# A change to a kernel

A Trainium2 kernel in raw Bass. Each change is traced through the code before it is run; then its result is given, and at the end why.

## The inputs

From the reference program:

~~~python
D_MODEL = 1024
BATCH = 1
SEQ = 256
DEPTH = 2
GRID_W = 64
CTX_LEN = 256
N_MIXERS = 2
N_HEADS = 16
HEAD_DIM = D_MODEL // N_HEADS
NA_KH = 8
NA_KW = 16
NA_QCB = NA_KW
NA_KCB = 2 * NA_KW
WA_KV_HEADS = 4
WA_GROUPS = N_HEADS // WA_KV_HEADS
WA_WINDOW = 128
WA_BLOCK = 128
D_FF = 2816
FFN_RES = 0.5
ROPE_BASE = 10000.0
N_MOD = 9
ALPHA = (2 * DEPTH) ** 0.25
BETA = (8 * DEPTH) ** -0.25
LN_EPS = 1e-5
NEG_INF = -1e30
N_NA_LAYERS = (DEPTH + 1) // 2
N_WA_LAYERS = DEPTH // 2
SGU_HEADS = 4
SGU_HEAD_DIM = 64
SGU_W = SGU_HEADS * SGU_HEAD_DIM
CHUNK = 128
FNET_GROUPS = 4
FNET_GROUP_DIM = 64
FNET_W = FNET_GROUPS * FNET_GROUP_DIM
MLA_HEADS = 4
QK_NOPE_DIM = 128
QK_ROPE_DIM = 64
QK_DIM = QK_NOPE_DIM + QK_ROPE_DIM
V_DIM = 128
Q_LORA = 256
KV_LORA = 128
MLA_W = MLA_HEADS * V_DIM
Q_BLOCK = 128
ROPE_THETA = 10000.0
OFF_U = 0
OFF_V = OFF_U + SGU_W
OFF_F = OFF_V + SGU_W
OFF_Q = OFF_F + FNET_W
OFF_KV = OFF_Q + Q_LORA
OFF_KR = OFF_KV + KV_LORA
N_EXPERTS = 16
EPS = 1e-6
def setup_inputs(seed=0):
    out = dict(first_inputs(seed))
    for name, value in second_inputs(seed + 1).items():
        if name != "x":
            out[name + "_2"] = value
    return out
def setup_inputs(seed=0):
    import zlib
    import numpy as np
    out = dict(_drawn_inputs(seed))
    spreads = {}
    factors = {'ctx': 3.528,
     'b_mod': 7.356,
     'na_rpb': 8.0,
     'wa_sinks': 8.0,
     'ctx_2': 3.392,
     'b_ada_2': 4.233,
     'sgu_norm_2': 8.0,
     'b_sgu_2': 8.0,
     'q_lora_norm_2': 8.0,
     'kv_lora_norm_2': 8.0,
     'q_norm_2': 8.0,
     'k_norm_2': 8.0}
    for name, (base, spread) in spreads.items():
        noise = np.random.default_rng([zlib.crc32(name.encode()), seed]).standard_normal(out[name].shape)
        drawn = base * np.exp(spread * noise) if base else spread * noise
        out[name] = __import__('jax').numpy.asarray(drawn.astype(out[name].dtype))
    for name, factor in factors.items():
        out[name] = (out[name] * factor).astype(out[name].dtype)
    return out
~~~

## The kernel

This version passes the check below. Parts that the changes do not touch are left out, as marked.

~~~python
# ... lines 1 to 4 stand in the diff
from concourse import mybir
F32 = mybir.dt.float32
F32R = mybir.dt.float32r
ALU = mybir.AluOpType
ACT = mybir.ActivationFunctionType
AXX = mybir.AxisListType.X
ds = bass.ds
P = 128
D = 1024
KD = D // P
S = 256
C = 256
T = S + C
LAT, CTX = slice(0, S), slice(S, T)
GROUPS = (LAT, CTX)
NORM_BANKS = (4, 6)
DEPTH = 2
FF = 2816
FT = FF // P
HALVES = ((0, 12), (12, 10))
GRID_W = 64
ROWS = S // GRID_W
HEADS = 16
HD = 64
NA_KH, NA_KW = 8, 16
RPB_PAD = 48
RPB_W = 2 * NA_KW - 1 + 2 * RPB_PAD
ALPHA = float((2 * DEPTH) ** 0.25)
LN_EPS, RMS_EPS = 1e-5, 1e-6
NEG = -1e30
RING = 4
AHEAD = 3
MOD_RING = 4
MOD_COLS = 1024
FIRST_BLOCKS = 2
RIDERS = (
    ((("w_mod", 0, 2, 2, 2, 2), ("w_ada_2", 1, 3, 1, 1, 1)), (("w_mod", 0, 6, 1, 2, 4),),
     (("w_mod", 0, 4, 2, 2, 2), ("w_ada_2", 1, 4, 1, 1, 1)), (("w_mod", 0, 7, 1, 2, 4),)),
    ((("w_mod", 0, 8, 1, 2, 2), ("w_mod", 1, 0, 1, 2, 2), ("w_mod", 1, 7, 1, 1, 1)), (("w_mod", 1, 3, 1, 2, 2), ("w_mod", 1, 5, 1, 1, 2)),
     (("w_mod", 1, 1, 2, 2, 2), ("w_ada_2", 1, 2, 1, 1, 1)), (("w_mod", 1, 4, 1, 2, 4),)),
    ((("w_ada_2", 1, 0, 2, 2, 2), ("w_mod", 1, 8, 1, 1, 1)), (("w_ada_2", 0, 3, 1, 2, 2), ("w_mod", 1, 6, 1, 1, 2)),
     (("w_ada_2", 0, 0, 2, 2, 2), ("w_ada_2", 1, 5, 1, 1, 1)), (("w_ada_2", 0, 4, 1, 2, 4),)),
# ... lines 47 to 53 left out
RING_SLOTS = tuple(tuple(2 * r + e for r in ring for e in range(2)) for ring in ((5, 6, 0, 1, 2, 3, 4), (7, 5, 6, 0, 1, 2, 3, 4)))
EXPERT_UNIT = 2048
# ... lines 56 to 62 left out
    at, out = 0, {}
# ... lines 64 to 74 left out
        at, w = lay[name]
# ... lines 76 to 125 left out
for _i, _tile in enumerate(VEC_TILES):
# ... lines 127 to 130 left out
class Counts:
    def __init__(self, sems, start=()):
        self.sems, self.n, self.var, self.last = sems, dict(start), {}, None
    def sem(self, key):
        return self.sems[key.split(":")[0]]
    def value(self, key, more=0):
        return self.n.get(key, 0) + self.var.get(key, 0) + more
    def next(self, key, k=1):
        self.n[key] = self.n.get(key, 0) + k
        return self.sem(key), self.value(key)
    def peek(self, key, more=0):
        return self.sem(key), self.value(key, more)
    def filled(self, b):
        return self.sems[f"bank_ready{b}"], self.value(f"bank_read{b}")
# ... lines 145 to 153 left out
        before = dict(self.n)
# ... lines 155 to 167 left out
SEMS = (
# ... lines 169 to 183 left out
    + [f"expert_full{r}" for r in range(len(RING_SLOTS[1]))]
# ... lines 185 to 190 left out
def ffn_loops(riders):
    yield "up", 0, 0, 1, 1, None
    for half, (_, nf) in enumerate(HALVES):
        for kind, first, last, ridden in (("up", 1 - half, nf // 2, riders[2 * half]), ("down", 0, KD // 2, riders[2 * half + 1])):
# ... lines 195 to 200 left out
N_LOADS = DEPTH + 4 + 2 + 1 + 1 + 6 + 4
def build(nc, a, out):
# ... lines 203 to 205 left out
    def at(name, shape, dt, offset):
        return nc.alloc_sbuf_tensor_at(name, shape, dt, offset=offset)
# ... lines 208 to 213 left out
    ring_at = top[0]
# ... lines 215 to 220 left out
    big = top[0]
# ... lines 222 to 230 left out
    eps_ln, eps_rms, eps_eps = small[:, 61:62], small[:, 62:63], small[:, 63:64]
    sinks, nsinks = small[:, 8:24], small[:, 24:40]
    KB = 1024
    hsum = tmp[:, 3, :]
    vrow = at("vrow", [P, 4, P], F32, big)
    xtok = at("xtok", [P, 4, D], F32, big + 2 * KB)
    hhi = at("hhi", [P, 12, T], F32R, big)
    hlo = at("hlo", [P, 12, T], F32R, big + 24 * KB)
    hm = at("hm", [P, KD, T], F32, big + 48 * KB)
    mrow = at("mrow", [P, MOD_COLS // 4], F32, big + 48 * KB)
    acc = at("acc", [P, 2, MOD_COLS], F32, big + 52 * KB)
    first_row = at("first_row", [P, MOD_COLS // 4], F32, big + 34 * KB)
    ctx_in = at("ctx_in", [P, KD, T], F32, xin_at + 16 * KB)
    aohi = at("aohi", [P, KD, T], F32R, big)
    aolo = at("aolo", [P, KD, T], F32R, big + 16 * KB)
    qW = at("qW", [P, 4, S], F32, big + 32 * KB)
    kW = at("kW", [P, 2, T], F32, big + 36 * KB)
    vF = at("vF", [P, T], F32, big + 40 * KB)
    vW = at("vW", [P, 2, 4, P], F32, big + 42 * KB)
    masked = at("masked", [P, 2, T + 8], F32, big + 46 * KB)
    pTW = at("pTW", [P, 2, 4, S], F32, big + 56 * KB)
    qN = at("qN", [P, 2, T], F32, big + 32 * KB)
    kN = at("kN", [P, 2, T], F32, big + 36 * KB)
    vN = at("vN", [P, 2, 4, P], F32, big + 40 * KB)
    vT = at("vT", [P, T], F32, big + 44 * KB)
    probN = [at("probN0", [P, 2, T], F32, big + 46 * KB), tmp[:, 0:2, :]]
    pTN = [at(f"pTN{g}", [P, 2, 4 - 2 * g, S], F32, big + o * KB) for g, o in enumerate((50, 58))]
    gate_row = tables[:, lay["dft_n"][0]:lay["dft_n"][0] + D]
    outT = at("outT", [P, 2, D], F32, big)
    px = at("px", [P, 9, T], F32, big)
    vtok = at("vtok", [P, 4, 2 * P], F32, big + 8 * KB)
    fd = at("fd", [P, 4, 4 * P], F32, big + 12 * KB)
    wsT = tmp[:, 2, :].rearrange("p (h c) -> p h c", c=P)
    kr_raw = tmp[:, 3, :]
    gated = at("gated", [P, 2, 2, P], F32, big + 18 * KB)
    qn = at("qn", [P, 4, T], F32, big + 20 * KB)
    qr = at("qr", [P, 2, T], F32, big + 28 * KB)
    kn = at("kn", [P, 4, T], F32, big + 32 * KB)
    kr = at("kr", [P, 2, T], F32, big + 40 * KB)
    vt = at("vt", [P, 4, T], F32, big + 44 * KB)
    sq = at("sq", [P, 6, T], F32, big + 52 * KB)
# ... lines 272 to 279 stand in the diff
    ohw = tmp
    small_at = top[0]
    mod_ring = at("mod_ring", [P, MOD_RING, MOD_COLS], F32, small_at)
    first_mod = [at(f"first_mod{i}", [P, KD // 2, MOD_COLS], F32, o) for i, o in enumerate(
        (xin_at, xin_at + 16 * KB, small_at, big + 18 * KB))]
    assert small_at + 16 * KB <= nc.sbuf_usable_end
    probW = [at(f"probW{i}", [P, 2, T + 8], F32, o) for i, o in enumerate((big + 51 * KB, small_at))]
    bt = [at(f"bt{i}", [P, 2, 2, T], F32, small_at + 8 * KB * i) for i in range(2)]
    assert small_at + 16 * KB <= nc.sbuf_usable_end
    wuq = new("wuq", [P, 2, 768])
    wukv = new("wukv", [P, D])
    wsgu = new("wsgu", [P, 4, P])
    bsgu = new("bsgu", [P, 2, P])
    wr = new("wr", [P, KD, N_EXP])
    st = at("st", [P, N_EXP // 2, S], F32, small_at)
    aff = new("aff", [P, 4, 2 * N_EXP])
    top8 = new("top8", [P, 8])
    wr_scaled = new("wr_scaled", [P, 2, KD, 2 * N_EXP])
    spread_cols = new("spread_cols", [P, KD, 4, KD])
    gains = new("gains", [P, 4, KD])
    shifted = new("shifted", [P, 2, N_EXP])
    tok_stat = new("tok_stat", [P, 4, 4])
    oh = at("oh", [P, 4, N_EXP, CAP], F32R, small_at)
    ysb = at("ysb", [P, D], F32, small_at + 8 * KB)
    hid = wr_scaled.rearrange("p g k e -> p (g k e)")
    hid_at = tables_at + 4 * lay["wa_mask"][0]
    hidT = at("hidT", [P, 4, P], F32, hid_at)
    sg = at("sg", [P, D_EXP], F32, hid_at + 2 * KB)
    def tab(name, *cols):
        at0, w = lay[name]
        return tables[:, at0:at0 + w] if not cols else tables[:, at0 + cols[0]:at0 + cols[1]]
    def v(name, i=0, n=None):
        tile, row, cnt = VEC[name]
        return vec[:, tile, row + i:row + i + (cnt - i if n is None else n)]
    MOD_IN = (0, 1, 0, 2)
    def mcol(m, j, k, g):
        return mod[:, MOD_IN[m], j * KD + k, g:g + 1]
    SHIFT1, SCALE1, GATE1, SHIFT2, SCALE2, GATE2, SHIFT3, SCALE3, GATE3 = range(9)
    with ExitStack() as ctx:
        s = {name: ctx.enter_context(nc.semaphore(name)) for name in SEMS}
        bank = [ctx.enter_context(nc.psum_tensor(f"bank{b}", [P, T], F32)) for b in range(8)]
# ... lines 321 to 326 left out
        def coming_products(n):
            if n < 3:
                return range(8 * n, 8 * n + 8)
            at0 = 24 + 6 * (n - 3)
            return range(at0, min(at0 + 6, 24 * (KD - 1)))
        def tiles_done(n):
            return [i // KD % 3 for i in coming_products(n) if i % KD == KD - 1]
        def mirrored(x):
            v = x.rearrange("p (r c) -> p r c", c=GRID_W)
            steps = [list(d) for d in v.ap]
            steps[2][0] = -steps[2][0]
            return bass.AP(v.tensor, v.offset + GRID_W - 1, steps)
        WA_STEPS = 16
        WA_COMING = {-1: ("q", 2, 0, KD), 0: ("q", 3, 0, KD), 1: ("k", 1, 0, KD // 2), 2: ("k", 1, KD // 2, KD), 3: ("q", 4, 0, KD),
                     4: ("q", 5, 0, KD), 6: ("v", 1, 0, KD // 2), 7: ("v", 1, KD // 2, KD), 8: ("q", 6, 0, KD), 9: ("q", 7, 0, KD)}
        WA_TURNS = {0: (0, "q", 2), 2: (1, "q", 3), 3: (1, "k", 1), 4: (0, "q", 4), 5: (0, "q", 5), 8: (0, "v", 1), 9: (0, "q", 6), 10: (1, "q", 7)}
        ROPED = [("k", 0), ("q", 0), ("q", 1)] + [x[1:] for _, x in sorted(WA_TURNS.items()) if x[1] != "v"]
        NA_BEGUN = {27: [(0, k) for k in range(5)], 28: [(0, 5)] + [(1, k) for k in range(3)], 29: [(1, k) for k in range(3, 6)] + [(0, 6)],
                    30: [(1, 6)] + [(2, k) for k in range(3)], 31: [(2, k) for k in range(3, 7)]}
        WA_BEGUN = {10: [(0, k) for k in (0, 2, 1, 3)], 11: [(1, k) for k in (0, 2, 1, 3)], 12: [(2, k) for k in (0, 2, 1, 3)],
                    13: [(0, 4), (0, 6)], 14: [(1, 4), (1, 6)], 15: [(2, 4), (2, 6)]}
        MLA_BEGUN = ({3: [(0, 2), (0, 3)], 4: [(1, 2), (1, 3)], 5: [(0, 0), (0, 1)], 6: [(1, 0), (1, 1), (0, 4)], 7: [(0, 5), (1, 4), (1, 5)]},
                     {1: [(0, 2), (0, 3)], 2: [(1, 2), (1, 3), (0, 0), (0, 1)], 3: [(1, 0), (1, 1), (0, 4), (0, 5), (1, 4), (1, 5)]})
        MLA_SPLIT = ((3, 5), (1, 2))
        WA_LOADS = [1, 1, 1, 2, 2] + [2 if WA_COMING[n_][0] == "q" else 1 for n_ in sorted(WA_COMING) if WA_COMING[n_][3] == KD]
        def two_heads(j):
            first = j // 4 * 8 + j % 4
            return first, first + 5 - 2 * (j % 2)
        def outputs(x, j):
            tile = j // 4 * 4 + j % 4 // 2
            return x[:, tile:tile + 3:2, LAT]
        def roped(kind, j):
            return kW[:, j, LAT] if kind == "k" else qW[:, j % 4, :]
        IN_ORDER = (8, 6, 7, 9, 4, 5, 2, 3, 0, 1)
        def mla_steps(ctx_too):
            for pair in range(MLA_HEADS // 2):
                for g in range(2 if ctx_too else 1):
                    for tt in range(2):
                        yield pair, g, tt, 4 - 2 * g, tt == 1 and g == int(ctx_too)
        def gather_bank(g, k, groups):
            return 4 + k % 2 + 2 * g if groups == 2 else 4 + k % 4
# ... lines 368 to 387 stand in the diff
            if kind == "up":
                return [(s["up_used"], done)]
            lat = 2 * (l * PAIRS + p) + part + 1
            return [(s[f"down_used{i}"], lat), (s[f"down_used{2 + i}"], lat)]
        @block.sync
        def _(sp):
            n = Counts(s)
            unit_no = [0]
            def unit(src, width):
                slot = unit_no[0] % RING
                unit_no[0] += 1
                sp.wait_ge(*n.next("split_ready"))
                kt, cols = src.shape[1], src.shape[2]
                dst = raw[:, slot, 0:kt * cols].rearrange("p (k c) -> p k c", k=kt)
                sp.dma_start(dst, src).then_inc(s[f"raw_full{slot}"], 16)
            def up_down(w_in, w_out, riders, after_three=None):
                wi = w_in.rearrange("(k p) n -> p k n", p=P)
                wo = w_out.rearrange("(k p) n -> p k n", p=P)
                for kind, half, start, times, reps, rider in ffn_loops(riders):
                    f0, nf = HALVES[half]
                    with n.loop(sp, times, dict(split_ready=4 * reps)) as i:
                        for u in range(4 * reps):
                            rep, q = u // 4, u % 4
                            if after_three and q == 3:
                                after_three()
                                after_three = None
                            if kind == "up":
                                f, part = q // 2, q % 2
                                unit(wi[:, :, ds(i * (256 * reps) + ((f0 + 2 * (start + rep) + f) * P + part * FF), P)], 1024)
                            else:
                                d, part = q // 2, q % 2
                                k0 = f0 + part * (nf // 2)
                                unit(wo[:, k0:k0 + nf // 2, ds(i * (256 * reps) + (2 * (start + rep) + d) * P, P)], nf // 2 * P)
            def columns(w, tiles):
                view = w.rearrange("(k p) n -> p k n", p=P)
                with n.loop(sp, tiles // 4, dict(split_ready=4)) as i:
                    for j in range(4):
                        unit(view[:, :, ds(i * 512 + j * P, P)], 1024)
            sp.wait_ge(*n.next("zeroed"))
            for name in ("c", "c_ctx", "c_2", "c_ctx_2"):
                tile, row, cnt = VEC[name]
                src = a[name] if name in ("c_ctx", "c_ctx_2") else a[name][0]
                sp.dma_start(vrow[row:row + cnt, tile, :], src.rearrange("(r c) -> r c", c=P)).then_inc(s["inputs_loaded"], 16)
            sp.dma_start(tables[:, 0:P], a["tables"][:, 0:P]).then_inc(s["inputs_loaded"], 16)
            first = a["w_mod"][0].rearrange("(h k p) n -> h p k n", k=KD // 2, p=P)
            def first_block(i):
                for half in range(2):
                    sp.dma_start(first_mod[2 * i + half][:, :, :], first[half][:, :, i * MOD_COLS:(i + 1) * MOD_COLS])\
                        .then_inc(s[f"mod_first{2 * i + half}"], 16)
            first_block(0)
            for g, name in enumerate(("x", "ctx")):
                sp.dma_start(xtok[:, 2 * g:2 * g + 2, :],
                             a[name][0].rearrange("(t p) d -> p t d", p=P)).then_inc(s["tokens_loaded"], 16)
            def scale_and_tables():
                at0 = lay["fold"][0]
                sp.dma_start(tables[:, at0:], a["tables"][:, at0:]).then_inc(s["fold_loaded"], 16)
                first_block(1)
                sp.dma_start(tables[:, P:at0], a["tables"][:, P:at0]).then_inc(s["tables_loaded"], 16)
            for l in range(DEPTH):
                if l == 0:
                    up_down(a["ffn_w_in"][0, 0], a["ffn_w_out"][0, 0], RIDERS[0], scale_and_tables)
                else:
                    up_down(a["ffn_w_in"][1, 0], a["ffn_w_out"][1, 0], RIDERS[2])
                if l == 0:
                    w = a["na_w_qkv"][0].rearrange("(k p) n -> p k n", p=P)
                    with n.loop(sp, 2, dict(split_ready=12)) as i:
                        for j in range(4):
                            for part in range(3):
                                unit(w[:, :, ds(i * 512 + (j * P + part * D), P)], 1024)
                    columns(a["na_w_o"][0], KD)
                else:
                    w = a["wa_w_qkv"][0].rearrange("(k p) n -> p k n", p=P)
                    def two_queries(j):
                        slot = unit_no[0] % RING
                        unit_no[0] += 1
                        sp.wait_ge(*n.next("split_ready"))
                        dst = raw[:, slot, :].rearrange("p (k c) -> p k c", k=KD)
                        for e, head in enumerate(two_heads(j)):
                            sp.dma_start(dst[:, :, e * HD:(e + 1) * HD], w[:, :, head * HD:(head + 1) * HD]).then_inc(s[f"raw_full{slot}"], 16)
                    def keys_or_values(first):
                        unit(w[:, :, D + first * P:D + (first + 1) * P], 1024)
                    keys_or_values(0)
                    keys_or_values(2)
                    two_queries(0)
                    two_queries(1)
                    for step_no in sorted(WA_COMING):
                        kind, j, first, _ = WA_COMING[step_no]
                        if kind == "q":
                            two_queries(j)
                        elif first == 0:
                            keys_or_values(j + 2 * (kind == "v"))
                    columns(a["wa_w_o"][0], KD)
                up_down(a["ffn_w_in"][l, 1], a["ffn_w_out"][l, 1], RIDERS[2 * l + 1])
            for l in range(DEPTH):
                w = a["w_in_2"][l].rearrange("(k p) n -> p k n", p=P)
                for j in IN_ORDER:
                    unit(a["w_kr"][l].rearrange("(k p) n -> p k n", p=P) if j == 9 else w[:, :, j * P:(j + 1) * P], 1024)
# ... lines 485 to 495 stand in the diff
                        sp.wait_ge(s["split_ready"], RING + issued)
                    elif slot == 2:
                        sp.wait_ge(s["units_done"], RING + issued)
                    if kind == "down":
# ... lines 500 to 506 stand in the diff
                            sp.wait_ge(sem, value)
            for half in range(2):
                for t, key in enumerate(("out_ready", "out_copied")):
                    sp.wait_ge(*n.next(key))
                    part = slice(half * 512, (half + 1) * 512)
                    sp.dma_start(out[0, t * P:(t + 1) * P, part], outT[:, t, part]).then_inc(s["stored"], 16)
            sp.wait_ge(*n.next("stored", 4 * 16))
        @block.tensor
        def _(pe):
            n = Counts(s, {"split_ready:use": RING, "macs_done": MACS_AHEAD})
            use_no = [0]
            pe.sem_inc(s["units_done"], RING)
            pe.sem_inc(s["row_summed"], 4)
            for b in range(8):
                pe.sem_inc(s[f"bank_read{b}"], 1)
            def acquire(b):
                pe.wait_ge(*n.next(f"bank_read{b}:free"))
            def evacuated(b):
                pe.wait_ge(*n.peek(f"bank_read{b}:free", 1))
            def passed():
                pe.sem_inc(s["pe_passed"], 1)
            def unit():
                slot = use_no[0] % RING
                use_no[0] += 1
                pe.wait_ge(*n.next("split_ready:use"))
                return slot
            def warm(b, times, width=S):
                evacuated(b)
                for _ in range(times):
                    pe.matmul(bank[b][:, 0:width], tab("ident"), tables[:, 0:width], start=True, stop=True, skip_group_check=True)
            def mod_step(b, k, weights, name="w_mod"):
                cond = conds[:, int(name == "w_ada_2")]
                four = weights.rearrange("p (j q c) -> p q j c", j=2, q=4)
                for q in range(4):
                    pe.matmul(bank[b][32 * q:32 * q + 32, 0:MOD_COLS // 4], cond[:, k, :], four[:, q],
                              start=(k == 0), stop=(k == KD - 1), skip_group_check=True).then_inc(s[f"mod_used{q}"], 1)
            def turn_row(b, row, read=None):
                for j in range(2):
                    mm = pe.matmul(bank[b][:, 8 * j:8 * j + 8], row[:, j * P:(j + 1) * P], tab("fold"), start=True, stop=True,
                                   skip_group_check=True)
                    if j == 0 and read is not None:
                        mm.then_inc(s[f"bank_ready{read}"], 1)
                mm.then_inc(s[f"bank_ready{b}"], 1)
            def first_mods():
                for i in range(FIRST_BLOCKS):
                    acquire(i)
                    for k in range(KD):
                        part = 2 * i + k // (KD // 2)
                        if k % (KD // 2) == 0:
                            pe.wait_ge(*n.next(f"mod_first{part}", 16))
                        mod_step(i, k, first_mod[part][:, k % (KD // 2), :])
# ... lines 558 to 563 left out
            def product(b, slot, kt, k0, hi, lo, cols, first, last, x_wait=False, done="units_done", w0=0):
                for k in range(kt):
                    if x_wait:
                        pe.wait_ge(*n.next("x_ready"))
                    wh, wl = (w[:, slot, (w0 + k) * P:(w0 + k + 1) * P] for w in (whi, wlo))
# ... lines 569 to 595 left out
            def first_products(banks, all_cols, before, spare, width=S):
# ... lines 597 to 601 left out
                for k in range(KD):
                    pe.wait_ge(s["x_ready"], before + k + 1)
                    for b, slot in zip(banks, slots):
                        cols = all_cols[b] if isinstance(all_cols, tuple) else all_cols
                        wh, wl = (w[:, slot, k * P:(k + 1) * P] for w in (whi, wlo))
# ... lines 607 to 616 left out
            def mean_of(g):
# ... lines 618 to 621 left out
                for j, x in enumerate(summed):
# ... lines 623 to 643 left out
            def stop_by_halves(tiles, lat_banks, ctx_banks, hi, lo, turn=None):
                slots = []
                for parts, b in zip(tiles, lat_banks):
                    acquire(b)
                    for j, (k0, kt) in enumerate(parts):
# ... lines 649 to 653 left out
                for i, (parts, b) in enumerate(zip(tiles, ctx_banks)):
                    acquire(b)
                    for j, (k0, kt) in enumerate(parts):
                        slot, last = slots[i * len(parts) + j], j == len(parts) - 1
                        if i + j == 0:
                            product(b, slot, 3, k0, hi, lo, CTX, True, False, done=None)
                            mean_of(0)
                            product(b, slot, kt - 3, k0 + 3, hi, lo, CTX, False, last, w0=3)
                        else:
                            product(b, slot, kt, k0, hi, lo, CTX, j == 0, last)
# ... lines 664 to 667 left out
            def products_by_halves(banks, lat_only=None):
                before = input_tiles(2)
                slots = []
                def tile(b, slot, g, k, last, done):
                    wh, wl = (w[:, slot, k * P:(k + 1) * P] for w in (whi, wlo))
# ... lines 673 to 682 left out
                for g in range(2):
                    for k in range(KD):
                        pe.wait_ge(s["x_ready"], before + g * KD + k + 1)
                        for j, b in enumerate(banks[:2]):
# ... lines 687 to 696 left out
            def up_down(cols, riders, new_cond=False, new_context=False, by_halves=False):
                before = None if by_halves else input_tiles()
                for kind, half, start, times, reps, rider in ffn_loops(riders):
# ... lines 700 to 702 left out
                    if new_context and (kind, half, start) == ("down", 0, 0):
# ... lines 704 to 710 left out
                    if kind == "down" and start == 0:
# ... lines 712 to 714 left out
                    used = [0, 1, 2, 3] if kind == "up" else [0, 1]
                    loop = {"split_ready:use": 4 * reps, **{f"bank_read{b}:free": reps for b in used}, **{f"bank_read{b}:free": 1 for b in [6, 7] * m},
                            **{f"mod_full{r}": 16 * m * KD // MOD_RING for r in range(MOD_RING)}, "macs_done": rider[3] * KD if on_dve else 0}
                    with n.loop(pe, times, loop):
                        if kind == "up" and half == 0 and start == 0:
# ... lines 720 to 727 left out
                            continue
                        divided = cols.stop == T and (kind, half) == ("down", 1)
                        for u in range(4 * reps):
# ... lines 731 to 743 left out
                            if kind == "up":
                                acquire(q)
                                product(q, unit(), KD, 0, xhi, xlo, cols, True, True)
                            else:
                                b, part = q // 2, q % 2
                                if part == 0:
# ... lines 750 to 752 left out
                                product(b, unit(), nf // 2, part * (nf // 2), hhi, hlo, cols, part == 0, part == 1)
# ... lines 754 to 875 left out
            def window():
# ... lines 877 to 879 left out
                def scores(n_):
                    j, tt = n_ // 2, n_ % 2
                    if tt == 0:
                        pe.wait_ge(s["q_ready"], rope0 + ROPED.index(("q", j)) + 1)
# ... lines 884 to 897 left out
                def coming(n_):
                    kind, t, k0, k1 = WA_COMING[n_]
                    b = "kvq".index(kind)
# ... lines 901 to 986 left out
            for l in range(DEPTH):
                ctx_too = l < DEPTH - 1
# ... lines 989 to 1006 left out
            def small_product(b, pairs, o=slice(0, T), rows=slice(0, P), acq=True, ready=True):
                if acq:
                    acquire(b)
                for j, (lhs, rhs) in enumerate(pairs):
# ... lines 1011 to 1013 left out
            for l in range(DEPTH):
                ctx_too = l < DEPTH - 1
# ... lines 1016 to 1088 left out
                for j, x in enumerate((qr[:, 0, LAT], qr[:, 1, LAT], kr[:, 0, LAT], kr[:, 1, LAT])):
# ... lines 1090 to 1114 left out
                def fourier(i):
                    acquire(i)
                    for g in range(len(tts) // 2):
                        for part in range(2):
                            for t in range(2):
                                mm = pe.matmul(bank[i][:, g * S:(g + 1) * S], fd[:, 2 * g + t, i * S + part * P:i * S + (part + 1) * P],
                                               tab("dft_n", (2 * part + t) * S, (2 * part + t + 1) * S),
                                               start=(part + t == 0), stop=(part + t == 2), skip_group_check=True)
                    mm.then_inc(s["mixed"], 1)
                def gate(half):
# ... lines 1125 to 1174 left out
                gate(0)
                for n_, (pair, g, tt, nk, last) in enumerate(steps):
# ... lines 1177 to 1188 left out
                    if n_ == 0 and ctx_too:
                        gate(1)
# ... lines 1191 to 1275 left out
                def gate_up(p, i, steps=range(KD)):
                    if steps.start == 0:
                        acquire(i)
                    for j in steps:
                        if j % 4 == 0:
                            names = [(kind, i, j // 4) for kind in ("gate", "up")]
                            slots = [expert_slot(l, p, name)[1] for name in names]
                            for name in names:
                                pe.wait_ge(*expert_full(l, p, name))
                        for g in range(groups if p + i == 0 else 0):
                            pe.wait_ge(*placed[g, j])
                        for part, done in enumerate(("gate_used", "up_used")):
                            mm = pe.matmul(bank[i][part * HD:part * HD + ns, :], gathered[l][:, j, 2 * p + i, 0:ns],
                                           experts[slots[part]][:, j % 4 * 512:(j % 4 + 1) * 512],
# ... lines 1290 to 1298 left out
                def down(p):
# ... lines 1300 to 1302 left out
                    for j in range(4):
                        if j % 2 == 0:
                            names = [("down", i, j // 2) for i in range(2)]
                            slots = [expert_slot(l, p, name)[1] for name in names]
                            for name in names:
                                pe.wait_ge(*expert_full(l, p, name))
                        for half in range(groups):
                            for t in range(4):
                                i = t % 2
                                g, part = (t // 2, half) if ctx_too else (0, t // 2)
                                mm = pe.matmul(bank[2 + part][t * CAP:(t + 1) * CAP, :], hidT[:, j, i * HD + g * CAP:i * HD + (g + 1) * CAP],
                                               experts[slots[i]][:, j % 2 * D + part * 512:j % 2 * D + (part + 1) * 512],
# ... lines 1315 to 1323 left out
                def add_outputs(p, rounds):
                    for r in rounds:
# ... lines 1326 to 1328 left out
                        mm = pe.matmul(bank[4 + r][:, :], st[0:HD, p, t * P:(t + 1) * P], ysb[0:HD, half * 512:(half + 1) * 512],
                                       start=False, stop=(p == PAIRS - 1), skip_group_check=True)
                        if p == PAIRS - 1:
# ... lines 1332 to 1365 left out
                for p in range(PAIRS):
# ... lines 1367 to 1384 left out
                    down(p)
                combine(PAIRS - 1, range(4))
        @block.scalar
        def _(act):
# ... lines 1389 to 1391 left out
            loads = deque()
# ... lines 1393 to 1397 left out
            def split():
# ... lines 1399 to 1401 left out
                slot = split_no[0] % RING
                split_no[0] += 1
                act.wait_ge(*n.next(f"raw_full{slot}", 16 * (loads.popleft() if loads else 1)))
                act.wait_ge(*n.next("units_done:free"))
                act.activation(whi[:, slot, :], raw[:, slot, :], ACT.Copy).then_inc(*n.mark("hi_ready"))
# ... lines 1407 to 1413 left out
            def condition(name):
                tile, row, cnt = VEC[name]
                src = vec[:, tile, row:row + 2 * KD].rearrange("p (g k) -> p k g", g=2)
                own()
                act.activation(conds[:, int(name != "c"), :, 0:2], src, ACT.Silu).then_inc(*n.mark("cond_ready"))
# ... lines 1419 to 1436 left out
            def input_of(src, scale, bias, cols, split_too=True):
                groups = [(g, c) for g, c in enumerate(GROUPS) if c.start < cols.stop]
                written = []
                for k in range(KD + 1):
                    if k < KD:
                        act.wait_ge(*n.next("scaled"))
                        for g, c in groups:
                            x = 1.0 if scale is None else scale(k, g)
                            act.activation(hm[:, k, c], src[:, k, c], ACT.Identity, bias=bias(k, g), scale=x)\
# ... lines 1446 to 1450 left out
            def halves_modulated(m, scale):
                for g, c in enumerate(GROUPS):
# ... lines 1453 to 1485 left out
            def up_down(cols, riders, next_loads=()):
                for kind, half, start, times, reps, rider in ffn_loops(riders):
                    m = rider is not None
                    on_dve = m and rider[3] > 0
                    used = [0, 1, 2, 3] if kind == "up" else [0, 1]
                    last = next_loads and (kind, half) == ("down", 1)
                    assert not last or times == 1
                    for runs in (times,):
                        with n.loop(act, runs, strides(reps, **{f"bank_read{b}": reps for b in used}, **{f"bank_read{b}": 1 for b in [6, 7] * m},
                                                       **{f"mod_used{q}": KD * (m and not on_dve) for q in range(4)}, row_summed=4 * on_dve)):
                            for step_no in range(2 * reps):
# ... lines 1497 to 1499 left out
                                if cols.stop == T and (kind, half) == ("down", 1) and step_no == 2 * reps - 2:
# ... lines 1501 to 1511 left out
                                if kind == "up":
# ... lines 1513 to 1531 left out
            def neighbourhood():
# ... lines 1533 to 1552 left out
                for n_ in range(STEPS):
                    pair, g, tt, nk = step(n_)
                    for e in range(2):
                        act.wait_ge(*n.filled(5 + e))
                        src = bank[5 + e][:, 0:nk * P].rearrange("p (k q) -> p k q", q=P)
                        act.activation(pTN[g][:, e, :, tt * P:(tt + 1) * P], src, ACT.Copy).then_inc(*n.mark(f"bank_read{5 + e}"))
# ... lines 1559 to 1576 left out
            def window():
# ... lines 1578 to 1605 left out
                for n_ in range(WA_STEPS):
# ... lines 1607 to 1609 left out
                    for e in range(2):
                        act.wait_ge(*n.filled(5 + e))
                        src = bank[5 + e][:, :].rearrange("p (k q) -> p k q", q=P)
                        act.activation(pTW[:, e, :, tt * P:(tt + 1) * P], src, ACT.Copy).then_inc(*n.mark(f"bank_read{5 + e}"))
# ... lines 1614 to 1618 left out
                    if ends:
                        kind, t, _, _ = WA_COMING[n_]
                        act.wait_ge(*n.next("units_done"))
                        move(kind, t, "kvq".index(kind))
# ... lines 1623 to 1629 left out
            def out_projection(by_halves):
                if by_halves:
                    for i, b in enumerate((0, 1, 2, 3, 0, 1)):
# ... lines 1633 to 1647 left out
            for l in range(DEPTH):
# ... lines 1649 to 1651 left out
            for name, src in (("b_ada", a["b_ada_2"].rearrange("l (r c) -> (l r) c", c=P)), ("sgu", a["sgu_norm_2"].rearrange("l (r c) -> (l r) c", c=P)),
# ... lines 1653 to 1655 left out
                act.dma_start(vrow[row:row + cnt, tile, :], src).then_inc(s["inputs_loaded"], 16)
            for name, src in (("qr", a["q_norm_2"][:, P:QK_DIM]), ("kr", a["k_norm_2"][:, P:QK_DIM])):
                tile, row, cnt = VEC[name]
                for e in range(2):
                    act.dma_start(vrow[row:row + cnt, tile, e * HD:(e + 1) * HD], src).then_inc(s["inputs_loaded"], 16)
# ... lines 1661 to 1674 left out
            for l in range(DEPTH):
                ctx_too = l < DEPTH - 1
# ... lines 1677 to 1709 left out
            def copy(b, dst, src):
                act.wait_ge(*n.filled(b))
                act.activation(dst, src, ACT.Copy).then_inc(*n.mark(f"bank_read{b}"))
            n.next("h_ready", 7)
            for l in range(DEPTH):
                ctx_too = l < DEPTH - 1
# ... lines 1716 to 1796 left out
                for n_, (pair, g, tt, nk, last) in enumerate(steps):
                    for e in range(2):
                        act.wait_ge(*n.filled(5 + e))
                        src = bank[5 + e][:, 0:nk * P].rearrange("p (k q) -> p k q", q=P)
                        act.activation(pT2[:, e, 0:nk, tt * P:(tt + 1) * P], src, ACT.Copy).then_inc(*n.mark(f"bank_read{5 + e}"))
# ... lines 1802 to 1827 left out
                for i in range(2 * nt):
                    tt, half, b = i // 2, i % 2, 5 + i % 3
                    act.wait_ge(*n.filled(b))
                    src = bank[b][:, :].rearrange("p (a j) -> p j a", j=KD)
                    dst = (slice(0, P), slice(0, KD), tt, slice(half * HD, (half + 1) * HD))
                    act.activation(token_parts[l][2][dst], src, ACT.Copy, scale=inverse[:, tt:tt + 1]).then_inc(*n.mark("act"))
                    act.activation(token_parts[l][0][dst], src, ACT.Copy, scale=inverse[:, tt:tt + 1]).then_inc(*n.mark("token_hi"))
# ... lines 1835 to 1846 left out
                for k in range(KD):
# ... lines 1848 to 1851 left out
                    for g, b in enumerate(banks):
# ... lines 1853 to 1869 left out
                for p in range(PAIRS):
# ... lines 1871 to 1911 left out
        def _(dve):
# ... lines 1913 to 1920 left out
            def split():
# ... lines 1922 to 1924 left out
                slot = split_no[0] % RING
                split_no[0] += 1
                dve.wait_ge(*n.next("hi_ready"))
                dve.tensor_tensor(wlo[:, slot, :], raw[:, slot, :], whi[:, slot, :].bitcast(F32), ALU.subtract)\
# ... lines 1929 to 1945 left out
            def row_slices(rider, first, count):
                name, _, _, conds_n = rider
                for k in range(first, first + count):
# ... lines 1949 to 1973 left out
            def modulate(m, shift, scale):
                for k in range(KD + 1):
                    if k < KD:
                        for g, cols in enumerate(GROUPS):
# ... lines 1978 to 1994 left out
            def residual(b, m, gate, k, cols):
                groups = GROUPS if cols.stop == T else (LAT,)
                for g, gc in enumerate(groups):
# ... lines 1998 to 2000 left out
                    dve.scalar_tensor_tensor(x, bank[b][:, gc].unsqueeze(1), mod[:, MOD_IN[m], ds(gate * KD + k, 1), g], x, ALU.mult, ALU.add)\
                        .then_inc(*n.mark(f"bank_read{b}" if last else "dve"))
            def halved_residual(g, b, m, gate, k):
# ... lines 2004 to 2006 left out
                dve.scalar_tensor_tensor(x, bank[b][:, gc].unsqueeze(1), mod[:, MOD_IN[m], gate * KD + k:gate * KD + k + 1, g], x, ALU.mult, ALU.add)\
# ... lines 2008 to 2023 left out
            def stop_by_halves(ks, parts, lat_banks, ctx_banks, m, gate, norm, then, finish, early=0, rider=None):
                for _ in range(early):
                    split()
                for b, k in zip(lat_banks, ks):
                    dve.wait_ge(*n.next("half_made"))
                    halved_residual(0, b, m, gate, k)
# ... lines 2030 to 2038 left out
                for j, (b, k) in enumerate(zip(ctx_banks, ks)):
                    dve.wait_ge(*n.next("units_done", parts))
                    halved_residual(1, b, m, gate, k)
# ... lines 2042 to 2048 left out
                for g, c in enumerate(GROUPS):
# ... lines 2050 to 2064 left out
            def up_down(cols, m, gate, riders, norm, gate_rides=False, new_context=False, stop=None):
                scale_residual(cols, *norm)
                more = 1 if cols.stop == T else 0
                for kind, half, start, times, reps, rider in ffn_loops(riders):
                    rides = rider is not None
                    on_dve = rides and rider[3] > 0
                    used = [0, 1, 2, 3] if kind == "up" else [0, 1]
                    adding = kind == "down" and half == 1
                    divided = stop and adding
                    own_steps = 2 * reps if kind == "up" else (2 * more + 2 * adding) * reps
                    if new_context and (kind, half, start) == ("down", 0, 0):
# ... lines 2076 to 2078 left out
                    if gate_rides and kind == "down" and half == 0 and start == 0:
                        finish_mods(m, (), (gate,))
# ... lines 2081 to 2083 left out
                    with n.loop(dve, times, strides(reps, dve=own_steps, hidden_ready=2 * reps if kind == "up" else 0,
# ... lines 2085 to 2087 left out
                        for step_no in range(2 * reps):
                            rep, f = step_no // 2, step_no % 2
                            if divided and step_no == 2 * reps - 2:
                                split()
                                stop_by_halves((KD - 2, KD - 1), 2, (0, 1), (2, 3), m, gate, *stop, rider=(rider[0], rider[1], rider[2]))
# ... lines 2093 to 2098 left out
                            elif kind == "down":
# ... lines 2100 to 2105 left out
                            if kind == "down":
                                k = i * (2 * reps) + (2 * (start + rep) + f)
                                residual(f, m, gate, k, cols)
# ... lines 2109 to 2112 left out
                                continue
# ... lines 2114 to 2245 left out
            def window():
# ... lines 2247 to 2289 left out
                for n_ in range(WA_STEPS):
# ... lines 2291 to 2299 left out
                    if n_ in WA_COMING and WA_COMING[n_][3] == KD:
                        split()
                        n.next("units_done")
                        n.next(f"bank_read{'kvq'.index(WA_COMING[n_][0])}")
# ... lines 2304 to 2349 left out
            for l in range(DEPTH):
                ctx_too = l < DEPTH - 1
# ... lines 2352 to 2374 left out
            def rms_modulate(m, scale, cols, split_too):
                own()
                dve.sem_inc(*n.mark("h_ready"))
                groups = [(g, c) for g, c in enumerate(GROUPS) if c.start < cols.stop]
# ... lines 2379 to 2390 left out
            def copy(b, dst, src, key=None):
                dve.wait_ge(*n.filled(b))
                own()
                dve.tensor_copy(dst, src).then_inc(*n.mark(key or f"bank_read{b}"))
            own()
            dve.sem_inc(*n.mark("h_ready"))
            for l in range(DEPTH):
                ctx_too = l < DEPTH - 1
# ... lines 2399 to 2442 left out
                for j, x in enumerate((qr[:, 0, LAT], qr[:, 1, LAT], kr[:, 0, LAT], kr[:, 1, LAT])):
# ... lines 2444 to 2464 left out
                def gate(half):
# ... lines 2466 to 2494 left out
                for n_, (pair, g, tt, nk, last) in enumerate(steps):
# ... lines 2496 to 2500 left out
                    if n_ < len(tts) // 2:
                        gate(n_)
# ... lines 2503 to 2572 left out
                for k in range(KD):
# ... lines 2574 to 2577 left out
                    for g, b in enumerate(banks):
# ... lines 2579 to 2597 left out
                for p in range(PAIRS):
# ... lines 2599 to 2614 left out
                    if ctx_too:
                        n.next("bank_read2")
                        dve.tensor_copy(ysb[0:nt * CAP, 512:D], bank[3][P - nt * CAP:P, :]).then_inc(*n.mark("bank_read3"))
                        continue
                    if p == 0:
                        dve.wait_ge(*n.next("gate_moved"))
                    for half, rows in enumerate((slice(0, HD), slice(HD, P))):
# ... lines 2622 to 2636 left out
        def _(pool):
            n = Counts(s, {**BANKS, **{f"mod_used{q}": FIRST_BLOCKS * KD - MOD_RING for q in range(4)}, "macs_done": MACS_AHEAD})
            def ride(riders):
                for kind, half, start, times, reps, rider in ffn_loops(riders):
                    if rider is None:
                        continue
                    name, rl, block, conds_n = rider
                    rows = a[name][rl].rearrange("(k p) n -> k p n", p=P)
                    if conds_n:
# ... lines 2646 to 2653 left out
                        continue
# ... lines 2655 to 2674 left out
            with n.loop(pool, 2, dict(bank_read7=4, bias_loaded=8 * 64, bias_ready=8)) as i:
                for f in range(4):
                    pool.wait_ge(*n.peek("bank_read7", -1))
                    for e in range(2):
                        for t in range(2):
                            for r2 in range(2):
# ... lines 2681 to 2684 left out
                                src = bass.AP(rpb.tensor, rows.offset, [[1, GRID_W], [RPB_W, ROWS], [1, GRID_W]])
                                pool.dma_start(bt[f % 2][r2 * GRID_W:(r2 + 1) * GRID_W, e, t, 0:S].rearrange("p (r c) -> p r c", c=GRID_W),
                                               src).then_inc(s["bias_loaded"], 16)
# ... lines 2688 to 2705 left out
            for l in range(DEPTH):
                if l:
                    pool.wait_ge(*n.next("h_ready", 2))
                for dst, src in (
# ... lines 2710 to 2715 left out
                    pool.dma_start(dst, src).then_inc(s["small_loaded"], 16)
# ... lines 2717 to 2721 left out
                for g in range(groups):
                    pool.tensor_tensor(wr_scaled[:, g, :, 0:N_EXP], wr[:, :, :], mod[:, m, 4 * KD:5 * KD, g].unsqueeze(2).broadcast_to([P, KD, N_EXP]), ALU.mult)\
                        .then_inc(s["consts_in"], 1)
                    for i, j in enumerate((4, 3)):
# ... lines 2726 to 2733 left out
                for tt in range(2 * groups):
                    pool.wait_ge(*n.next("oh_ready"))
                    pool.tensor_tensor(ohw[:, tt, :].rearrange("p (e s) -> p e s", s=CAP), oh[:, tt, :, :].bitcast(F32),
                                       aff[:, order.index(tt), 0:N_EXP].unsqueeze(2).broadcast_to([P, N_EXP, CAP]), ALU.mult).then_inc(s["ohw_ready"], 1)
def lay_out(inputs):
# ... lines 2739 to 2742 left out
    arrays["w_kr"] = np.ascontiguousarray(np.repeat(arrays["w_in_2"][:, :, None, IN_W - QK_ROPE:], 2, 2).reshape(DEPTH, D, P))
    arrays["tables"] = make_tables()
    return arrays
def kernel(**inputs):
    import concourse.bacc as bacc
    from concourse.bass_utils import run_bass_kernel_spmd
# ... lines 2749 to 2755 left out
~~~

## The check

Each version is built for the chip and then run in the instruction-level simulator with its race detector on. The run must end, and the outputs must be finite and agree with the reference within bounds. A version can fail by a data race, a semaphore race, a deadlock, NaN or inf, wrong values, a read of memory that it has not written, or a refusal by the build. The simulator fills memory that was never written with NaN and refuses most reads of bytes that still belong to an earlier tile.

## Change 1, to the kernel above

~~~diff
--- before.py
+++ after.py
@@ -1,4 +1,4 @@
-from collections import deque
+from collections import Counter, deque
 from contextlib import ExitStack, contextmanager
 import numpy as np
 import concourse.bass as bass
@@ -272,8 +272,9 @@
     prob2 = at("prob2", [P, 2, T], F32, big + 52 * KB)
     pT2 = at("pT2", [P, 2, 4, S], F32, big + 56 * KB)
     gathered = [at(f"gathered{l}", [P, KD, N_EXP, (2 - l) * CAP], F32, big) for l in range(DEPTH)]
-    experts = [at(f"experts{2 * r + e}", [P, EXPERT_UNIT], F32, o + 8 * KB * e)
-               for r, o in enumerate([ring_at + 16 * KB * r for r in range(5)] + [big + 48 * KB, big + 32 * KB, big + 16 * KB]) for e in range(2)]
+    slots_at = [ring_at + 16 * KB * r for r in range(5)] + [big + 48 * KB, big + 32 * KB, big + 16 * KB]
+    experts = [at(f"experts{2 * r + e}", [P, EXPERT_UNIT], F32, o + 8 * KB * e) for r, o in enumerate(slots_at) for e in range(2)]
+    matrices = [at(f"matrices{r}", [P, 2 * EXPERT_UNIT], F32, o) for r, o in enumerate(slots_at)]
     tokens = [at(f"tokens{l}", [P, KD, 2, 4 - 2 * l, P], F32R, big) for l in range(DEPTH)]
     tokens_f = [at(f"tokens_f{l}", [P, KD, 2, 4 - 2 * l, P], F32, big) for l in range(DEPTH)]
     token_parts = [(tokens[l][:, :, 0], tokens[l][:, :, 1], tokens_f[l][:, :, 1]) for l in range(DEPTH)]
@@ -368,20 +369,36 @@
         def by_half(groups):
             return [2 * g + t for t in range(2) for g in range(groups)]
         PAIRS = N_EXP // 2
-        PAIR_UNITS = [(kind, i, part) for i in range(2) for part in range(2) for kind in ("gate", "up")]\
+        PIECES = [(kind, i, part) for i in range(2) for part in range(2) for kind in ("gate", "up")]\
             + [("down", i, part) for part in range(2) for i in range(2)]
-        LAYER_UNITS = PAIRS * len(PAIR_UNITS)
+        MATRICES = [(kind, i, part) for i in range(2) for kind in ("gate", "up") for part in range(2)]\
+            + [("down", i, part) for i in range(2) for part in range(2)]
+        PIECE_PAIRS = (0, PAIRS - 1)
+        N_PIECES = len(PIECES)
+        LAYER_UNITS = PAIRS * N_PIECES
+        def pair_units(p):
+            return PIECES if p in PIECE_PAIRS else MATRICES
         def expert_slot(l, p, name):
-            u = p * len(PAIR_UNITS) + PAIR_UNITS.index(name)
+            u = p * N_PIECES + pair_units(p).index(name)
             return u, RING_SLOTS[l][u % len(RING_SLOTS[l])]
+        def landings():
+            table, count = {}, Counter()
+            for l in range(DEPTH):
+                for p in range(PAIRS):
+                    for name in pair_units(p):
+                        slot = expert_slot(l, p, name)[1]
+                        if p not in PIECE_PAIRS:
+                            slot -= slot % 2
+                        if p in PIECE_PAIRS or name[2] == 0:
+                            count[slot] += 16
+                        table[l, p, name] = (s[f"expert_full{slot}"], count[slot])
+            return table
+        LANDED = landings()
         def expert_full(l, p, name):
-            u, slot = expert_slot(l, p, name)
-            earlier = 0
-            if l and slot in RING_SLOTS[0]:
-                earlier = len(range(RING_SLOTS[0].index(slot), LAYER_UNITS, len(RING_SLOTS[0])))
-            return s[f"expert_full{slot}"], 16 * (earlier + u // len(RING_SLOTS[l]) + 1)
+            return LANDED[l, p, name]
         def expert_used(l, u):
-            p, (kind, i, part) = u // len(PAIR_UNITS), PAIR_UNITS[u % len(PAIR_UNITS)]
+            p = u // N_PIECES
+            kind, i, part = pair_units(p)[u % N_PIECES]
             done = 2 * (l * N_EXP + 2 * p + i) + part + 1
             if kind == "gate":
                 return [(s["gate_used"], done)]
@@ -485,11 +502,16 @@
                 columns(a["w_out_2"][l], KD)
                 issued, ring = n.n["split_ready"], RING_SLOTS[l]
                 for u in range(LAYER_UNITS):
-                    p, (kind, i, part) = u // len(PAIR_UNITS), PAIR_UNITS[u % len(PAIR_UNITS)]
+                    p = u // N_PIECES
+                    kind, i, part = pair_units(p)[u % N_PIECES]
+                    whole = p not in PIECE_PAIRS
+                    if whole and part:
+                        continue
                     e, slot = 2 * p + i, ring[u % len(ring)]
                     if u >= len(ring):
-                        for sem, value in expert_used(l, u - len(ring)):
-                            sp.wait_ge(sem, value)
+                        for v_ in range(u, u + 1 + whole):
+                            for sem, value in expert_used(l, v_ - len(ring)):
+                                sp.wait_ge(sem, value)
                     elif u == 0:
                         sp.wait_ge(s["units_done"], RING + issued - (KD - 1))
                     elif slot == 0:
@@ -500,7 +522,10 @@
                         src = a["w_down_2"][l, e].rearrange("(p j) d -> p (j d)", p=P)
                     else:
                         src = a["w_gate_2" if kind == "gate" else "w_up_2"][l, e].rearrange("(p j) f -> p (j f)", p=P)
-                    sp.dma_start(experts[slot][:, :], src[:, part * EXPERT_UNIT:(part + 1) * EXPERT_UNIT]).then_inc(s[f"expert_full{slot}"], 16)
+                    if whole:
+                        sp.dma_start(matrices[slot // 2][:, :], src).then_inc(s[f"expert_full{slot}"], 16)
+                    else:
+                        sp.dma_start(experts[slot][:, :], src[:, part * EXPERT_UNIT:(part + 1) * EXPERT_UNIT]).then_inc(s[f"expert_full{slot}"], 16)
                 if l < DEPTH - 1:
                     for u in range(LAYER_UNITS - len(ring), LAYER_UNITS):
                         for sem, value in expert_used(l, u):
~~~

### Trace

1. Hunks in order.
- Import: adds `Counter`.
- Buffers: `slots_at` names the eight old 16 KiB offsets. `experts` keeps its addresses. `matrices{r}` is a [P, 4096] F32 view on each offset.
- Tables: `PAIR_UNITS` becomes `PIECES` for pairs 0 and 7, and `MATRICES` for pairs 1 to 6. `expert_full` reads a table from `landings()`. `expert_used` takes its names from `pair_units(p)`.
- Sync loop: inner pairs skip odd parts, wait for two earlier uses, and issue one DMA into `matrices[slot // 2]` on the even slot's semaphore.

2. Sizes. `EXPERT_UNIT` = 2048 elements = 8 KiB, so `experts{2r}` covers [o, o+8K) and `experts{2r+1}` covers [o+8K, o+16K). `matrices{r}` has 4096 elements = 16 KiB, exactly both. No byte is added.
- Gate source: `"(p j) f -> p (j f)"` with 1024 rows gives j = 8, f = 512, hence 4096 columns.
- Down source: 512 rows by 1024 gives j = 4, d = 1024, hence 4096.
- Both match `matrices[...][:, :]`. Old part 1 was columns 2048..4095, which now land in `experts{2r+1}`. F32 to F32, rows of 16 KiB on 128 partitions, issued from SP: no cast and few descriptors.

3. Does a whole matrix always start on an even slot with its partner next? Layer 0 ring: 10,11,12,13,0,...,9 (14 entries). Layer 1 ring: 14,15,10,11,12,13,0,...,9 (16). `N_PIECES` = 8 + 4 = 12, so u = 12p + idx. Part 0 sits at even idx in `MATRICES`, so u is even.
- Layer 0, first: u=12 gives slots 8,9; u=14 gives 10,11. Middle: u=48, 48%14=6 gives 2,3. Last whole: u=82, 82%14=12 gives 8,9.
- Layer 1: u=12 gives 6,7; u=14 gives 8,9; u=82, 82%16=2 gives 10,11.
- Both ring lengths are even, so no pair wraps apart.

4. Does PE read the half that holds its part? `slots = [expert_slot(l, p, name)[1] ...]`. For p=1 in layer 0, gate 0 parts 0 and 1 are u=12,13, slots 8,9; up 0 is u=14,15, slots 10,11. `experts[slots[part]][:, j % 4 * 512:...]` with j=0..3 reads slots 8 and 10, and j=4..7 reads 9 and 11. For down, idx 8,9 are i=0 parts 0,1 and idx 10,11 are i=1; `names = [("down", i, j // 2) for i in range(2)]` finds these by name. The changed order does not mix halves.

5. Do the landing counts match the increments? `landings()` walks l, p and names in SP's order. For inner pairs it forces the even slot and adds 16 only for `name[2] == 0`; part 1 follows directly and gets the same value.
- Layer 0 slot 10: u=0 gives 16, u=14 gives 32, ..., u=84 gives 112. SP increments at the same seven places.
- Slot 11: u=1 (piece) gives 16; u=15,29,43,57,71 land on slot 10's semaphore; u=85 (piece) gives 32. PE waits for 32 there, which SP supplies.
- Slot 9 in layer 0: u=13,27,...,83 are all inner, so no increment of its own and no wait on it.
- The table continues into layer 1 without a reset, as do the semaphores. A DMA counts complete only at its full 16 by the Trainium skill's DMA page; every threshold is a full multiple.

6. Could two DMAs on one semaphore be in flight together, so that one fills the other's count? The page warns of this. Slot 10: u=14 waits for `expert_used(0, 0)` and `expert_used(0, 1)`. Use of unit 0 means PE waited for 16 on slot 10, so the first DMA is finished. The same argument holds at u=28, which waits for 14 and 15.
At u=86 (piece, slot 12) the wait is for unit 72, gate part 0 of pair 6; PE had waited for that whole matrix. The semaphore may then rise while PE has yet to wait for part 1 (unit 73) at the older threshold. That threshold had been completely met by the matrix DMA before the piece DMA could be issued, so later increments cannot be what meets it. Closed by the order full, use, `wait_ge`, next DMA.

7. Are both halves free before a whole write? `for v_ in range(u, u + 1 + whole)` gives u and u+1.
- u=14, layer 0: units 0 (gate 0 part 0) and 1 (up 0 part 0): `gate_used` >= 1 and `up_used` >= 1.
- u=22: units 8 and 9, pieces down 0 part 0 and down 1 part 0, each with two down waits of value 1.
- u=48: units 34,35 of pair 2, idx 10,11: down 1 parts 0 and 1, lat = 2*2+1 and 2*2+2.
- Pair 7's pieces: u=87 writes only slot 13 and waits for unit 73, gate part 1. u=86 writes only slot 12 after part 0. Part 1 is not overwritten by the earlier piece.
No byte is written before its last reader under these waits.

8. First fill. In layer 0, u=12 is below 14 and whole: slots 8,9 at ring_at+64K. The first-fill branches test u==0, slot==0 and slot==2, all even and inside pair 0, so none is skipped with an odd part. The `units_done` wait at slot 2 precedes it on the same queue. In layer 1, u=12 and u=14 take slots 6,7 and 8,9, below 16, while slot 2 was passed at u=8. At the layer end the loop over the last 14 units calls `expert_used` for each, odd ones included.

9. Does the coarser order close a cycle? Using gate 0 part 0 needs up 0 part 0, now two units later. A whole load of u needs uses of u-14 and u-13.
- Pair p's idx 6 (up 1) waits for pair p-1's idx 4,5 (gate 1). Idx 8 waits for idx 6,7; idx 10 waits for idx 8,9, down 0.
- If PE runs all of `gate_up` for p before `down(p-1)`, it needs idx 0..7 of p, whose waits reach only idx 5 of p-1. No cycle.
- Down 0 part 0 of p-1 needs down 1 part 0, idx 10 of p-1, which waits for idx 8,9 of p-2.
- Pair 7, idx 0 waits for pair 5 idx 10; idx 11 waits for pair 6 idx 9.
The exact interleave of `gate_up` and `down` is left out, but the order just tested is also safe. Layer 1 has two more slots and is looser.

10. `expert_used` depends on kind, i, part and p, not on position: `done = 2 * (l * N_EXP + 2 * p + i) + part + 1`. PE still consumes part 0 then part 1 of each expert, so thresholds keep their meaning.

11. Names. `s` exists before `LANDED = landings()`; `v_`, `slots_at` and `matrices` are set before use. No printed line still uses `PAIR_UNITS`. Bytes written through `matrices` are read through `experts`, the same addresses, after `pe.wait_ge(*expert_full(...))`.

12. Weighing. No printed step ends in a fault. The riskiest new access is the 16 KiB write over two slots; `range(u, u + 1 + whole)` closes it, and the table's shared even-slot count closes the read of the upper half. A residual risk is how the simulator treats the two overlapping names. The forecast is a pass.

Verdict before the run: it passes the check (chance of passing: 91 in 100).

### Result

The version read memory that it had not written, or went out of bounds.

~~~text
RuntimeError: Attempt to read data for sbuf tensor experts8_109 (id: 66) accessed memory that's potentially conflicting with
  - matrices4_121 (line 207, 
~~~

## Trying a fix

The message, cut after "(line 207,", refuses a read through `experts8` because its bytes conflict with `matrices4`. In layer 0 the first whole load is u=12, slot 8: SP writes `matrices[8 // 2]`, while `gate_up` for pair 1 reads gate part 0 through `experts[8]`. Both names cover ring_at+64K, but they are separate allocations, and the write leaves the bytes with `matrices4`. The added `matrices` line and the DMA into it set this off; equal addresses and a complete semaphore do not change the owner. Every slot of pairs 1 to 6 has the same mismatch, and a later piece written through `experts` would sit beside it. A repair can give pieces, whole loads and readers one tensor per 16 KiB. Making `experts` slices of `matrices` mends all these places at the declaration.

~~~diff
--- before.py
+++ after.py
@@ -274,6 +274,6 @@
     gathered = [at(f"gathered{l}", [P, KD, N_EXP, (2 - l) * CAP], F32, big) for l in range(DEPTH)]
     slots_at = [ring_at + 16 * KB * r for r in range(5)] + [big + 48 * KB, big + 32 * KB, big + 16 * KB]
-    experts = [at(f"experts{2 * r + e}", [P, EXPERT_UNIT], F32, o + 8 * KB * e) for r, o in enumerate(slots_at) for e in range(2)]
     matrices = [at(f"matrices{r}", [P, 2 * EXPERT_UNIT], F32, o) for r, o in enumerate(slots_at)]
+    experts = [m[:, e * EXPERT_UNIT:(e + 1) * EXPERT_UNIT] for m in matrices for e in range(2)]
     tokens = [at(f"tokens{l}", [P, KD, 2, 4 - 2 * l, P], F32R, big) for l in range(DEPTH)]
     tokens_f = [at(f"tokens_f{l}", [P, KD, 2, 4 - 2 * l, P], F32, big) for l in range(DEPTH)]
~~~

Index 2r+e still selects offset o + 8 KiB * e, so addresses, shapes, counts and waits stay as they were, and no space is added. All accesses to a slot now name its `matrices` tensor, which removes the refused pair. Slicing a view again is already done with `tab` and `hid`. The remaining risks are a left-out use that needs a tensor handle, ownership judged by whole tensor where a piece fills only half, and a semaphore fault hidden until now. Chance of passing: 86 in 100.

The patched version passed the check.

The run confirms that one tensor for pieces, whole loads and readers satisfies the check; the patched version was not run on a chip. Addresses, DMAs, counts and waits are unchanged, so the patch only quiets the check; it gives up nothing of the change. The forecast's "already done with `tab` and `hid`" is not shown: `tab` slices `tables` once, and no printed line slices `hid`. Printed cases include `four[:, q]` and `cond[:, k, :]`, both in `mod_step`.

## Why change 1 failed

The rule comes from the check's own text: most reads of bytes that still belong to an earlier tile are refused. Before the change, each slot was written and read under its own `experts` allocation, so owner and reader agreed. From the code, PE waits for the full count before it reads the right bytes, so only the checker objects; the failing version was not run on a chip.

The trace in hindsight. Step 11 went wrong. It wrote "Bytes written through `matrices` are read through `experts`, the same addresses, after `pe.wait_ge(*expert_full(...))`" and closed on equal addresses plus a wait, as if the checker followed bytes alone. Listing slot 8 by name would have shown the fault: in layer 0 its units are 12, 26, 40, 54, 68 and 82, all in pairs 1 to 6, so `experts8` is never written under its own name there, yet it is read. Step 2 saw the exact overlap and checked only sizes and layout.

Step 12 called the overlapping names a "residual risk" and still forecast a pass, though the rule was stated. The slot sequence, landing counts, reuse waits and cycle check in steps 3 to 9 recount correctly, and the patched version keeps all of them.

To carry over. When a change adds a second SBUF allocation over existing addresses so that one transfer can fill several buffers, check under which allocation each byte is written and read. In this checker, for most reads, equal addresses and a correct wait do not make a write through one allocation readable through the other, while slices of one allocation passed.
